# A change to a kernel

A Trainium2 kernel in raw Bass. Each change is traced through the code before it is run; then its result is given, and at the end why.

## The inputs

From the reference program:

~~~python
D_MODEL = 1024
BATCH = 1
SEQ = 1024
DEPTH = 1
HEAD_DIM = 64
FOX_HEADS = 8
FOX_WIDTH = FOX_HEADS * HEAD_DIM
MLSTM_HEADS = 8
MLSTM_QK_DIM = 32
MLSTM_V_DIM = 64
MLSTM_QK_WIDTH = MLSTM_HEADS * MLSTM_QK_DIM
MLSTM_V_WIDTH = MLSTM_HEADS * MLSTM_V_DIM
MIX_WIDTH = FOX_WIDTH + MLSTM_V_WIDTH
CONV_WIDTH = 4
FOX_BLOCK = 128
MLSTM_CHUNK = 64
SPLIT_WIDTHS = (FOX_WIDTH, FOX_WIDTH, FOX_WIDTH, FOX_HEADS,
                MLSTM_QK_WIDTH, MLSTM_QK_WIDTH, MLSTM_V_WIDTH,
                MLSTM_HEADS, MLSTM_HEADS, MLSTM_V_WIDTH)
IN_PROJ_WIDTH = sum(SPLIT_WIDTHS)
N_EXPERTS = 32
TOP_K = 4
D_EXPERT = D_MODEL
SWIGLU_ALPHA = 1.702
SWIGLU_LIMIT = 7.0
MOE_BLOCK = 128
NORM_EPS = 1e-5
kernel_name = "hymba_fox_mlstm_moe_layer"
_drawn_inputs = setup_inputs
def setup_inputs(seed: int = 0) -> dict:
    key = jax.random.key(seed)
    ks = jax.random.split(key, 20)
    n = jax.random.normal
    L = DEPTH
    return {
        "x": n(ks[0], (BATCH, SEQ, D_MODEL), jnp.float32),
        "attn_norm_w": 1.0 + 0.02 * n(ks[1], (L, D_MODEL), jnp.float32),
        "w_in": n(ks[2], (L, D_MODEL, IN_PROJ_WIDTH), jnp.float32) * D_MODEL ** -0.5,
        "fox_f_bias": 3.0 + 0.5 * n(ks[3], (L, FOX_HEADS), jnp.float32),
        "fox_q_norm_w": 1.0 + 0.02 * n(ks[4], (L, HEAD_DIM), jnp.float32),
        "fox_k_norm_w": 1.0 + 0.02 * n(ks[5], (L, HEAD_DIM), jnp.float32),
        "fox_out_norm_w": 1.0 + 0.02 * n(ks[6], (L, FOX_WIDTH), jnp.float32),
        "mlstm_conv_w": 0.5 * n(ks[7], (L, CONV_WIDTH, 2 * MLSTM_QK_WIDTH), jnp.float32),
        "mlstm_i_bias": 0.1 * n(ks[8], (L, MLSTM_HEADS), jnp.float32),
        "mlstm_f_bias": 3.0 + 0.5 * n(ks[9], (L, MLSTM_HEADS), jnp.float32),
        "mlstm_out_norm_w": 1.0 + 0.02 * n(ks[10], (L, MLSTM_V_WIDTH), jnp.float32),
        "w_out": n(ks[11], (L, MIX_WIDTH, D_MODEL), jnp.float32) * MIX_WIDTH ** -0.5,
        "moe_norm_w": 1.0 + 0.02 * n(ks[12], (L, D_MODEL), jnp.float32),
        "router_w": n(ks[13], (L, D_MODEL, N_EXPERTS), jnp.float32) * D_MODEL ** -0.5,
        "router_b": 0.01 * n(ks[14], (L, N_EXPERTS), jnp.float32),
        "expert_w_gate_up": n(ks[15], (L, N_EXPERTS, D_MODEL, 2 * D_EXPERT), jnp.float32) * D_MODEL ** -0.5,
        "expert_b_gate_up": 0.01 * n(ks[16], (L, N_EXPERTS, 2 * D_EXPERT), jnp.float32),
        "expert_w_down": n(ks[17], (L, N_EXPERTS, D_EXPERT, D_MODEL), jnp.float32) * D_EXPERT ** -0.5,
        "expert_b_down": 0.01 * n(ks[18], (L, N_EXPERTS, D_MODEL), jnp.float32),
    }
def setup_inputs(seed=0):
    import zlib
    import numpy as np
    out = dict(_drawn_inputs(seed))
    spreads = {}
    factors = {'mlstm_i_bias': 8.0, 'expert_b_gate_up': 8.0, 'expert_b_down': 8.0}
    for name, (base, spread) in spreads.items():
        noise = np.random.default_rng([zlib.crc32(name.encode()), seed]).standard_normal(out[name].shape)
        drawn = base * np.exp(spread * noise) if base else spread * noise
        out[name] = __import__('jax').numpy.asarray(drawn.astype(out[name].dtype))
    for name, factor in factors.items():
        out[name] = (out[name] * factor).astype(out[name].dtype)
    return out
~~~

## The kernel

This version passes the check below. Parts that the changes do not touch are left out, as marked.

~~~python
import math
import concourse.bass as bass
from concourse import mybir
P = 128
D = 1024
S = 1024
TT = S // P
KT = D // P
H = 8
HD = 64
QK = 32
AUG = HD + 2
SC = 2 * HD
VA = HD + 1
NE = 32
TOPK = 4
CH = 512
# ... lines 18 to 23 left out
NW = 3 * UN
# ... lines 25 to 28 left out
HC = CH // 2
C_FQ, C_FK, C_FV, C_FF, C_MQ, C_MV, C_MI, C_MF, C_MO = 0, 512, 1024, 1536, 1544, 2056, 2568, 2576, 2584
def layer_kernel(nc, A, out):
    f32, f32r, i32, u32 = mybir.dt.float32, mybir.dt.float32r, mybir.dt.int32, mybir.dt.uint32
    ALU, ACT, AX = mybir.AluOpType, mybir.ActivationFunctionType, mybir.AxisListType
    X = AX.X
    base = (nc.sbuf_base + 63) // 64 * 64
    KB = 1024
    A_X = base
# ... lines 38 to 40 left out
    class Region:
        def __init__(self, at, size):
            self.at, self.end = at, at + size
        def take(self, name, shape, dt=f32):
            n = 4
            for d in shape[1:]:
                n *= d
            t = nc.alloc_sbuf_tensor_at(name, shape, dt, offset=self.at)
            self.at += (n + 63) // 64 * 64
            assert self.at <= self.end, name
            return t
# ... lines 52 to 66 left out
    ident = ext.take("ident", [P, P])
    A_CONST = ext.at
    ones = ext.take("ones", [P, P])
    before = ext.take("before", [P, P])
# ... lines 71 to 75 left out
    rmsB = ext.take("rmsB", [P, TT])
    A_TR = ext.at
# ... lines 78 to 104 left out
    R = r1c.take("R", [P, S])
# ... lines 106 to 120 left out
    SR = 3
# ... lines 122 to 138 left out
    ps = [bank_pairs[i // 2][:, (i % 2) * CH:(i % 2 + 1) * CH] for i in range(8)]
    def pair(i, n):
        return bank_pairs[i][:, 0:n]
    def dram(name, shape, dt=f32):
        return nc.dram_tensor(name, shape, dt, kind="Internal").ap()
# ... lines 144 to 159 stand in the diff
        return held[-1]
    def run(stage_):
        held.clear()
        stage_()
        nc.clear_and_free_semaphores(list(held))
        nc.all_engine_barrier(sem_only=True)
    def tok(t):
        return slice(t * P, (t + 1) * P)
    def bc(ap, shape):
        return ap.broadcast_to(shape)
# ... lines 170 to 175 left out
        def link(ins):
            n[0] += 1
            ins.then_inc(s, 1)
            eng.wait_ge(s, n[0])
# ... lines 180 to 230 left out
    def stage12():
# ... lines 232 to 234 left out
        s_ss, s_rstd, s_xn, s_tp, s_hi, s_hT = (sem("s1_" + n) for n in ("ss", "rstd", "xn", "tp", "hi", "hT"))
        s_ghi, s_g = sem("s1_ghi"), sem("s1_g")
        s_raw = [sem(f"s1_raw{q}") for q in range(4)]
        s_whi, s_w, s_wused = sem("s1_whi"), sem("s1_w"), sem("s1_wused")
# ... lines 239 to 242 left out
        s_scaled, s_sent = sem("s1_scaled"), [sem(f"s1_sent{i}") for i in range(SR)]
        s_kraw, s_qraw, s_kaug = [sem("s1_kraw0"), sem("s1_kraw1")], sem("s1_qraw"), sem("s1_kaug")
        s_e, s_ln, s_tr, s_R = (sem("s1_" + n) for n in ("e", "ln", "tr", "R"))
# ... lines 246 to 248 left out
        s_qzero, s_qz, s_uz, s_sel, s_init = s2("qzero"), s2("qz"), s2("uz"), s2("sel"), s2("init")
        s_cv, s_sg, s_qk, s_kt, s_ktok = s2("conv"), s2("sig"), s2("qkt"), s2("kt"), s2("ktok")
        s_mb, s_exin, s_ex = s2("mb"), s2("exin"), s2("ex")
# ... lines 252 to 264 left out
        with nc.Block() as block:
# ... lines 266 to 386 left out
            def _(pool):
# ... lines 388 to 441 left out
                def exponents(t):
                    pool.wait_ge(s_mx[t % 2], 16 * (t // 2 + 1))
                    pool.tensor_tensor(MBC[:, t % 2], bc(causalT[:].unsqueeze(1), [P, H, P]), MBC[:, t % 2], ALU.subtract).then_inc(s_Dm, 1)
# ... lines 445 to 615 left out
            def _(dve):
# ... lines 617 to 663 left out
                def state(t):
                    dve.wait_ge(s_upd, t + 1)
                    for h in range(H):
                        j, g = h % 4, h // 4
                        rows, cols = slice(32 * j, 32 * j + 32), slice(j * VA, (j + 1) * VA)
# ... lines 669 to 781 left out
            def _(pe):
                def group(x, between=None):
# ... lines 784 to 790 left out
                    for k in range(KT):
# ... lines 792 to 795 left out
                        if kind == "qk":
                            c, cols = tok(j // 2), slice((j % 2) * CH, (j % 2 + 1) * CH)
# ... lines 798 to 872 left out
                for g in range(2):
# ... lines 874 to 876 left out
                    cols = slice(g * CH, (g + 1) * CH)
# ... lines 878 to 974 left out
    wb4 = r4.take("wb4", [P, D])
    xr = r4.take("xr", [P, 2, D])
    h2T = r4.take("h2T", [P, KT, P])
    r4x = Region(A_X, 52 * KB)
    WRAW = [r4x.take("WRAW0", [P, KT, CH])]
# ... lines 980 to 985 stand in the diff
    expert = ext.take("expert", [P, SSB + 1])
# ... lines 987 to 1001 stand in the diff
    iotaR = r5.take("iotaR", [P, UN])
    iotaU = r5.take("iotaU", [P, NUM])
    tokid = r5.take("tokid", [P, TT])
    srow = r5.take("srow", [P, 1])
    onesR = r5.take("onesR", [P, P], f32r)
    beforeR = r5.take("beforeR", [P, P], f32r)
    selS = r5.take("selS", [P, TT, NE], f32r)
    selF = r5.take("selF", [P, TT, NE])
    posf = r5.take("posf", [P, TT * TOPK])
    posu = r5.take("posu", [P, TT * TOPK])
    posr = r5.take("posr", [P, TT * TOPK])
    nb = r5.take("nb", [P, NE])
    be = r5.take("be", [P, NE])
# ... lines 1015 to 1025 stand in the diff
    braw = Region(A_X + 60 * KB, 4 * KB).take("braw", [P, 2 * CH])
    sel = Region(A_TR, 4 * KB).take("sel", [P, TT * TOPK, NE])
    r5w = Region(A_X + 64 * KB, 10 * KB)
    oneR = r5w.take("oneR", [P, 2, TOPK, UN])
    tokR = r5w.take("tokR", [P, 2, TOPK, UN], f32r)
    oneU = r5w.take("oneU", [P, 2, TOPK, NUM], f32r)
    prod = Region(A_X + 120 * KB, 4 * KB).take("prod", [P, TT * TOPK, NE])
    G = Region(A_CONST + 2 * P * 4, KB).take("G", [P, TT, NE])
# ... lines 1034 to 1036 left out
    b_gu, b_dn = A["expert_b_gate_up"][0], A["expert_b_down"][0]
# ... lines 1038 to 1047 left out
    yb = r6e.take("yb", [P, 2, CH])
    yl = r6e.take("yl", [P, CH])
# ... lines 1050 to 1068 left out
    s_hi, s_w = nc.alloc_semaphore("s6_hi"), nc.alloc_semaphore("s6_w")
    s_sc = nc.alloc_semaphore("s6_rows_back")
    s_ic, s_xg = nc.alloc_semaphore("s6_ic"), [nc.alloc_semaphore(f"s6_xg{h}") for h in range(2)]
    def load_half(sp, c, e, hf):
        for g in range(2):
            ks = slice(hf * HK + 2 * g, hf * HK + 2 * g + 2)
            if c < GU:
                at = (c % 2) * D + (c // 2) * CH
# ... lines 1077 to 1122 left out
    def stage3():
# ... lines 1124 to 1133 left out
        def s4(n):
            return sem("s4_" + n)
        held.extend([*s_wr[0], *s_wr[1]])
        s_wb, s_rw, s_xr, s_st = s4("wb"), s4("rw"), [s4("x0"), s4("x1")], [s4("st0"), s4("st1")]
        s_sh = [s4("sh0"), s4("sh1")]
        s_whi1, s_wlo, s_pr, s_x1, s_ss, s_rs, s_h2, s_rT, s_h2T, s_l, s_lg = (s4(n) for n in ("hi", "w", "product", "x1d", "ss", "rs", "h2", "T", "h2T", "l", "lg"))
# ... lines 1140 to 1148 stand in the diff
        s_ic0 = s5("first_rows")
        def on_sync(sp):
# ... lines 1151 to 1176 left out
            sp.dma_start(wb4[:], A["moe_norm_w"][0].partition_broadcast(P)).then_inc(s_wb, 16)
            sp.dma_start(xr[:, 0], x2[tok(0), :]).then_inc(s_xr[0], 16)
            sp.wait_ge(s_pv, NU)
            sp.wait_ge(s_T, TURN_OF["out", NHEAD - 1] + 1)
# ... lines 1181 to 1186 stand in the diff
                        sp.wait_ge(s_x1, 2 * (t - 1))
                    sp.dma_start(xr[:, t % 2], x2[tok(t), :]).then_inc(s_xr[t % 2], 16)
# ... lines 1189 to 1192 left out
                if t == TT - 1:
                    sp.wait_ge(s_M, TT)
# ... lines 1195 to 1206 stand in the diff
                sp.wait_ge(s_st[i], 16 * HT)
                sp.wait_ge(s_sh[i], 16 * HT)
        def on_gpsimd(pool):
            link = chain(pool, "s3_pool")
            pool.tensor_copy(causR[:], causal[:])
            pool.tensor_copy(identR[:], ident[:]).then_inc(s_const, 1)
# ... lines 1213 to 1259 left out
            pool.iota(srow[:], pattern=[[1, 1]], base=0, channel_multiplier=1, allow_small_or_imprecise_dtypes=True)
            pool.iota(tokid[:], pattern=[[P, TT]], base=-S, channel_multiplier=1, allow_small_or_imprecise_dtypes=True).then_inc(s_it, 1)
            pool.tensor_copy(onesR[:], ones[:])
            pool.tensor_copy(beforeR[:], before[:]).then_inc(s_on, 1)
            pool.memset(absent[:, 0:1], float(S))
# ... lines 1265 to 1291 stand in the diff
            pool.wait_ge(s_ic0, 1)
            gather(pool, 0)
            pool.wait_ge(s_ix, 4)
# ... lines 1295 to 1300 stand in the diff
            def prepared(t, i):
# ... lines 1302 to 1305 left out
                if i < 2:
                    act.activation(KB_[:, 4 * g:4 * g + 4, tok(t)], src, ACT.Copy).then_inc(s_ta, 1)
# ... lines 1308 to 1360 left out
            for q in range(4):
                act.wait_ge(s_wr[1][q], 16)
                act.activation(WH[:, 1, 2 * q:2 * q + 2], WRAW[1][:, 2 * q:2 * q + 2], ACT.Copy).then_inc(s_whi1, 1)
            def turned_out(t, g):
                act.wait_ge(s_rT, 2 * t + g + 1)
                if t >= 1:
                    act.wait_ge(s_l, t)
                act.activation(h2T[:, 4 * g:4 * g + 4].rearrange("p k c -> p (k c)"), ps[4 + g], ACT.Copy).then_inc(s_h2T, 1)
            def squares_of(t):
# ... lines 1370 to 1382 stand in the diff
                    act.activation(btab[:], braw[:], ACT.Copy).then_inc(s_bt, 1)
                if t == TT - 1:
                    for hf in range(2):
                        act.wait_ge(s_raw[0][hf], 32)
                        split_hi(act, 0, hf)
# ... lines 1388 to 1406 stand in the diff
                    act.wait_ge(s_list, t - 1)
                act.activation(tokR[:, t % 2], oneR[:, t % 2], ACT.Copy, scale=tokid[:, t:t + 1]).then_inc(s_tok_r, 1)
            act.wait_ge(s_ixz, 1)
            act.wait_ge(s_list, TT)
            act.activation(idxall[0:UN, :, 0], ps[7][0:UN, 0:SBMAX + 2], ACT.Identity, bias=absent[0:UN, 0:1]).then_inc(s_ix, 1)
# ... lines 1412 to 1417 stand in the diff
                tokens_hi(act, h, h + 1)
        def on_vector(dve):
# ... lines 1420 to 1470 left out
            for u in range(NU):
# ... lines 1472 to 1482 left out
                if q is not None:
                    dve.wait_ge(s_whi, q + 1)
                    dve.tensor_tensor(WL[:, 0, 2 * q:2 * q + 2], WRAW[0][:, 2 * q:2 * q + 2], WH[:, 0, 2 * q:2 * q + 2].bitcast(f32), ALU.subtract).then_inc(s_wlo0, 1)
            def mixed_lo(t):
                dve.wait_ge(s_mhi, t + 1)
                dve.tensor_tensor(XT[:, t % 2, 1].rearrange("p k c -> p (k c)"), pair(1 if t == 0 else 3, D), XT[:, t % 2, 0].bitcast(f32).rearrange("p k c -> p (k c)"), ALU.subtract).then_inc(s_mlo, 1)
            def route(t):
                dve.wait_ge(s_l, t + 1)
                dve.wait_ge(s_rs, t + 1)
# ... lines 1492 to 1497 stand in the diff
                link(dve.tensor_tensor(sel[:, ks], bc(iotaE[:].unsqueeze(1), [P, TOPK, NE]), bc(ixf[:, ks].unsqueeze(2), [P, TOPK, NE]), ALU.is_equal))
                link(dve.tensor_reduce(selF[:, t], sel[:, ks].rearrange("p k e -> p e k"), X, ALU.add))
                dve.tensor_copy(selS[:, t], selF[:, t]).then_inc(s_sel, 1)
            def residual(t, c):
# ... lines 1502 to 1514 stand in the diff
            for q in range(4):
                dve.wait_ge(s_whi1, q + 1)
                ks = slice(2 * q, 2 * q + 2)
                dve.tensor_tensor(WL[:, 1, ks], WRAW[1][:, ks], WH[:, 1, ks].bitcast(f32), ALU.subtract).then_inc(s_wlo, 1)
# ... lines 1519 to 1521 left out
            dve.wait_ge(s_it, 1)
            dve.tensor_tensor(rw[:], rw[:], bc(wbT[:].unsqueeze(2), [P, KT, NE]), ALU.mult).then_inc(s_rww, 1)
            dve.memset(onesE[:], 1.0)
            link(dve.memset(rowkey[:], -1.0))
            for g in range(4):
# ... lines 1527 to 1532 stand in the diff
                residual(t, 1)
                if t == 1:
# ... lines 1535 to 1540 stand in the diff
                    rows = slice(at, at + NE)
                    dve.tensor_tensor(btab[rows], braw[rows], btab[rows].bitcast(f32), ALU.subtract)
                if t >= 1:
                    route(t - 1)
# ... lines 1545 to 1557 stand in the diff
            link(dve.tensor_scalar(nb[:], nb[:], MAGIC, None, ALU.add))
# ... lines 1559 to 1608 left out
        def on_tensor(pe):
# ... lines 1610 to 1730 left out
            def mixed(t):
# ... lines 1732 to 1735 left out
                if t == HT:
# ... lines 1737 to 1739 left out
                for k in range(KT):
# ... lines 1741 to 1748 stand in the diff
                last.then_inc(s_pr, 1)
            def later_tiles(t):
                pe.wait_ge(s_sel, t + 1)
                n = TT - t
                o = ps[6][:, (t + 1) * NE:(TT + 1) * NE].rearrange("p (a e) -> p a e", e=NE)
                pe.matmul(o, onesR[:], bc(selS[:, t:t + 1], [P, n, NE]), start=t == 0, stop=False)
            def turn(t, g):
# ... lines 1756 to 1764 stand in the diff
                    pe.wait_ge(s_rww, 1)
                for k in range(KT):
                    if k % 4 == 0:
                        pe.wait_ge(s_h2T, 2 * t + k // 4 + 1)
                    last = pe.matmul(ps[4][:, 0:NE], h2T[:, k], rw[:, k], start=k == 0, stop=k == KT - 1)
# ... lines 1770 to 1773 left out
            for t in range(TT):
# ... lines 1775 to 1783 left out
                project(t, 1)
# ... lines 1785 to 1799 stand in the diff
            pe.matmul(ps[6][:, 0:NE], beforeR[:], selS[:, 0], start=False, stop=False)
# ... lines 1801 to 1806 stand in the diff
                for i in range(2):
                    pe.matmul(ps[5][:, 0:TT * NE], onesR[:], selS[:].rearrange("p t e -> p (t e)"), start=True, stop=True)
                pe.wait_ge(s_tok_r, t + 1)
                pe.wait_ge(s_one_u, t + 1)
                for k in range(TOPK):
                    last = pe.matmul(ps[7][0:UN, 0:NUM], tokR[:, t % 2, k], oneU[:, t % 2, k], start=t == 0 and k == 0, stop=t == TT - 1 and k == TOPK - 1)
                last.then_inc(s_list, 1)
            pe.wait_ge(s_diag, 1)
            pe.matmul(ps[2][:, 0:SSB + 1], ones[:], diag[:], start=True, stop=True).then_inc(s_exp, 1)
            pe.wait_ge(s_tab, 1)
            for j in range(3):
                last = pe.matmul(ps[3][0:1, j * UN:j * UN + SSB + 1], entf[:, j:j + 1], ident[:, 0:SSB + 1], start=True, stop=True)
            last.then_inc(s_tb, 1)
            pe.wait_ge(s_ix, 4)
            for h in range(2):
# ... lines 1822 to 1833 stand in the diff
        s_mm, s_ea, s_up = s6("mm"), s6("evict_act"), s6("up")
# ... lines 1835 to 1840 left out
        held.extend([*s_raw[0], *s_raw[1], *s_raw[2], s_hi, s_w, s_ic, s_sc, *s_xg])
# ... lines 1842 to 1851 stand in the diff
            return slice((c - GU) * UN, (c - GU + 1) * UN), slice((NCH - 1 - c) * UN, (NCH - c) * UN)
        def pick(n):
            return n // 8, n % 8 // 4, n % 4
        def superblocks(eng, narrow, wide):
            eng.wait_ge(s_blocks, 2)
            n = eng.value_load(nblk[0:1, 0:1], min_val=1, max_val=SSB)
            with eng.Fori(0, SSB) as s:
                with eng.If(s < n):
                    two = eng.value_load(tab[0:1, bass.ds(s, 1), 2:3], min_val=0, max_val=1)
                    with eng.If(two > 0):
                        wide(s)
                    with eng.Else():
                        narrow(s)
                with eng.Else():
                    eng.nop()
            return n
        def on_sync(sp):
            def wait(s_, value):
                sp.wait_ge(s_, value)
                sp.sem_inc(s_waited, 1)
# ... lines 1872 to 1875 left out
            def weights(s):
                e, en = begin(s)
                for c in range(NCH):
                    wait(s_w, s * N2 + (2 * (c + 2) + 2))
                    load_half(sp, (c + 5) % NCH, e if c == 0 else en, 1)
                    wait(s_w, s * N2 + (2 * (c + 3) + 1))
                    load_half(sp, c, en, 0)
            sp.wait_ge(s_w, 4)
            load(sp, 4, 0)
# ... lines 1885 to 1894 stand in the diff
        def on_gpsimd(pool):
            def wait(s_, value):
                pool.wait_ge(s_, value)
                pool.sem_inc(s_waited, 1)
# ... lines 1899 to 1915 left out
            def main_rows():
                return bass.IndirectOffsetOnAxis(ap=ycur[:, 0:1], axis=0)
            def left_rows():
                return bass.IndirectOffsetOnAxis(ap=ycur[:, 1:2], axis=0)
            def rows_in(s, both):
                fb = pool.value_load(tab[0:1, bass.ds(s, 1), 1:2], min_val=0, max_val=SBMAX - 1)
                wait(s_sc, s * 32 + 32)
# ... lines 1923 to 1932 stand in the diff
                e = pool.value_load(tab[0:1, bass.ds(s, 1), 0:1], min_val=0, max_val=NE - 1)
                wait(s_pg, s * 64 + 64)
# ... lines 1935 to 1944 stand in the diff
                en = begin(s)
                rows_in(s, False)
                wait(s_bu, s + 1)
# ... lines 1948 to 1950 left out
            def wide(s):
                en = begin(s)
                for i in range(G2):
                    if i == G2 // 2:
                        rows_in(s, True)
                    at = (i % 2) * HC
# ... lines 1957 to 1959 left out
                wait(s_bu, s + 1)
# ... lines 1961 to 1965 left out
            columns(0)
# ... lines 1967 to 1976 stand in the diff
                act.activation(A2[:, 4 * a:4 * a + 4, HI[0]], ps[4 + a].rearrange("p (k c) -> p k c", k=4), ACT.Copy, scale=1.0 / ALPHA).then_inc(s_ahi, 4)
            def block_hi(s, i):
                act.wait_ge(s_a, s * G2 + (2 + i + 1))
                act.activation(A2[:, i, HI_ALL], qa[:, (i % 2) * HC:(i % 2) * HC + NW], ACT.Copy, scale=1.0 / ALPHA).then_inc(s_ahi, 1)
# ... lines 1981 to 1993 left out
            def narrow(s):
# ... lines 1995 to 2019 left out
            def wide(s):
# ... lines 2021 to 2023 left out
                for n in range(GN):
                    a, g, j = pick(n)
                    i, at = 4 * a + j, (n % 2) * NW
# ... lines 2027 to 2040 left out
                for c in range(GU, NCH):
                    act.wait_ge(s_mm, s * N4 + (4 * c + 4))
                    kept, moved = of_left(c)
# ... lines 2044 to 2059 stand in the diff
                dve.scalar_tensor_tensor(out=A2[:, 4 * a:4 * a + 4, LO[0]], in0=ps[4 + a].rearrange("p (k c) -> p k c", k=4), scalar=1.0 / ALPHA,
                                         in1=A2[:, 4 * a:4 * a + 4, HI[0]].bitcast(f32), op0=ALU.mult, op1=ALU.subtract).then_inc(s_act, 4)
# ... lines 2062 to 2083 left out
            def narrow(s):
# ... lines 2085 to 2106 left out
            def wide(s):
                for n in range(GN):
                    a, g, j = pick(n)
                    i, at = 4 * a + j, (n % 2) * NW
# ... lines 2111 to 2141 left out
            dve.sem_inc(s_yl, 2)
# ... lines 2143 to 2161 stand in the diff
                pe.wait_ge(s_x, s * 2 + 2)
                pe.sem_inc(s_waited, 1)
                tokens(pe, h)
            def product(s, o, c, left, ks):
                for k in ks:
                    if k % HK == 0:
                        pe.wait_ge(s_w, s * N2 + (2 * c + 1 + k // HK))
# ... lines 2169 to 2186 left out
            def narrow(s):
                begin(s)
                for c in range(NCH):
# ... lines 2190 to 2196 left out
                    if c < GU:
                        biased = bias_in(o, c)
# ... lines 2199 to 2214 left out
            def wide(s):
# ... lines 2216 to 2239 left out
                for c in range(GU, NCH):
# ... lines 2241 to 2250 left out
                    last.then_inc(s_mm, 2)
# ... lines 2252 to 2269 stand in the diff
        sp_b, pool_b, act_b, dve_b, pe_b = stage6()
# ... lines 2271 to 2311 left out
~~~

## The check

Each version is built for the chip and then run in the instruction-level simulator with its race detector on. The run must end, and the outputs must be finite and agree with the reference within bounds. A version can fail by a data race, a semaphore race, a deadlock, NaN or inf, wrong values, a read of memory that it has not written, or a refusal by the build. The simulator fills memory that was never written with NaN and refuses most reads of bytes that still belong to an earlier tile.

## Change 1, to the kernel above

~~~diff
--- before.py
+++ after.py
@@ -144,16 +144,16 @@
     dQ, dK, dC = dram("dQ", [S, 2 * CH]), dram("dK", [S, 2 * CH]), dram("dC", [2, H, S])
     dV, dMV, dMO = dram("dV", [S, CH]), dram("dMV", [S, CH]), dram("dMO", [S, CH])
     dM = dram("dM", [H, S])
-    dX1, dH2 = dram("dX1", [S, D]), dram("dH2", [S, D])
+    dH2 = dram("dH2", [S, D])
     dG = dram("dG", [S, 2 * NE])
     dNone = dram("dNone", [1, UN])
     dH2half = dH2.rearrange("s (a c) -> (s a) c", a=2)
-    dX1half = dX1.rearrange("s (a c) -> (s a) c", a=2)
     dGhalf = dG.rearrange("s (a e) -> (s a) e", a=2)
     x2 = A["x"].rearrange("b s d -> (b s) d")
     w_in = A["w_in"][0].rearrange("(k p) n -> p k n", p=P)
     w_out = A["w_out"][0].rearrange("(k p) n -> p k n", p=P)
     out2 = out.rearrange("b s d -> (b s) d")
+    out_half = out2.rearrange("s (a c) -> (s a) c", a=2)
     held = []
     def sem(name):
         held.append(nc.alloc_semaphore(name))
@@ -980,6 +980,8 @@
     XT = r4x.take("XT", [P, 2, 2, KT, P], f32r)
     WRAW.append(r4x.take("WRAW1", [P, KT, CH]))
     sqr4 = r4x.take("sqr4", [P, D])
+    XB = 4
+    x1 = Region(A_X + 32 * KB, 16 * KB).take("x1", [P, XB, D])
     idxall = ext.take("idxall", [P, SBMAX + 2, 2], u32)
     tab = ext.take("tab", [1, SSB + 1, 3], i32)
     nblk = ext.take("nblk", [1, 1], i32)
@@ -987,15 +989,20 @@
     rowkey = ext.take("rowkey", [P, 2])
     E1 = ext.at
     r4e = Region(E1, left - (E1 - A_E))
-    x1 = r4e.take("x1", [P, 2, D])
     h2 = r4e.take("h2", [P, 2, D])
+    bdr = Region(r4e.at, 4 * KB).take("bdr", [P, D])
+    yd = r4e.take("yd", [P, D])
+    bd3 = r4e.take("bd3", [P, D], f32r)
     rw = r4e.take("rw", [P, KT, NE])
     rb = r4e.take("rb", [P, NE])
     logits = r4e.take("logits", [P, TT, NE])
     NUM = SBMAX + 4
     r5 = Region(A_X + 52 * KB, 12 * KB)
     m8 = r5.take("m8", [P, TT, 8])
-    g4 = r5.take("g4", [P, TT, TOPK])
+    e4 = r5.take("e4", [P, TOPK])
+    negm = r5.take("negm", [P, TT])
+    zsum = r5.take("zsum", [P, TT])
+    G3 = r5.take("G3", [P, 3, NE], f32r)
     ix8 = r5.take("ix8", [P, TT, 8], u32)
     ixf = r5.take("ixf", [P, TT * TOPK])
     iotaE = r5.take("iotaE", [P, NE])
@@ -1015,11 +1022,11 @@
     bs = r5.take("bs", [P, NE])
     le = r5.take("le", [P, NE])
     ns = r5.take("ns", [P, NE])
+    onesE = r5.take("onesE", [P, NE])
+    entf = r5.take("entf", [P, 4])
+    GT = Region(r5.at, 2 * P * 2).take("GT", [P, P], f32r)
     se = r5.take("se", [P, NE])
     hot = r5.take("hot", [P, NE])
-    onesE = r5.take("onesE", [P, NE])
-    entf = r5.take("entf", [P, 4])
-    gsum = r5.take("gsum", [P, TT])
     diag = r5.take("diag", [P, SSB + 1])
     absent = r5.take("absent", [P, 3])
     rank = r5.take("rank", [P, TT, NE])
@@ -1140,9 +1147,10 @@
         s_M, s_mhi, s_mlo, s_rww = s4("M"), s4("mhi"), s4("mlo"), s4("rww")
         def s5(n):
             return sem("s5_" + n)
-        s_it, s_on, s_sel, s_rank, s_one_r, s_tok_r, s_one_u, s_list, s_e = (s5(n) for n in ("iota", "ones", "sel", "rank", "one_r", "tok_r", "one_u", "list", "exp"))
-        s_m, s_tab, s_tb, s_ix, s_ixz = s5("m"), s5("tabs"), s5("tab_rows"), s5("idx"), s5("idx_zero")
-        s_gates, s_G = s5("gates"), s5("gate_matrix")
+        s_it, s_on, s_sel, s_rank, s_one_r, s_tok_r, s_one_u, s_list = (s5(n) for n in ("iota", "ones", "sel", "rank", "one_r", "tok_r", "one_u", "list"))
+        s_tab, s_tb, s_ix, s_ixz = s5("tabs"), s5("tab_rows"), s5("idx"), s5("idx_zero")
+        s_ex, s_zr, s_G, s_gT, s_gt, s_gb, s_yd, s_xo = (s5(n) for n in ("exponents", "inverse_sums", "gates", "gates_turned", "gates_kept", "down_bias", "bias_out", "x1_biased"))
+        s_bd, s_bhi, s_blo = s5("down_rows"), s5("down_hi"), s5("down_lo")
         s_braw, s_diag, s_exp, s_bt, s_bT, s_btT = s5("braw"), s5("diag"), s5("expert"), s5("btable"), s5("bturned"), s5("btT")
         HT = TT // 2
         s_wlo0 = s4("w0")
@@ -1181,6 +1189,11 @@
             sp.dma_start(rw[:], A["router_w"][0].rearrange("(k p) e -> p k e", p=P)).then_inc(s_rw, 16)
             sp.dma_start(wbT[:], A["moe_norm_w"][0].rearrange("(k p) -> p k", p=P), allow_slow_non_contiguous=True).then_inc(s_rw, 16)
             sp.dma_start(rb[:], A["router_b"][0].partition_broadcast(P)).then_inc(s_rw, 16)
+            for g in range(3):
+                sp.dma_start(bdr[NE * g:NE * g + NE], b_dn).then_inc(s_bd, 16)
+            def finished(u):
+                sp.wait_ge(s_xo, u + 1)
+                sp.dma_start(out2[tok(u), :], x1[:, u % XB]).then_inc(s_st[u % 2], 16)
             for t in range(TT + 1):
                 if 1 <= t < TT:
                     if t >= 2:
@@ -1195,12 +1208,14 @@
                     load(sp, 0, 0)
                     load(sp, 1, 0)
                 if t >= 1:
-                    sp.wait_ge(s_x1, 2 * t)
-                    sp.dma_start(dX1[tok(t - 1), :], x1[:, (t - 1) % 2]).then_inc(s_st[(t - 1) % 2], 16)
                     sp.wait_ge(s_h2, t)
                     sp.dma_start(dH2[tok(t - 1), :], h2[:, (t - 1) % 2]).then_inc(s_sh[(t - 1) % 2], 16)
+                if t >= 3:
+                    finished(t - 3)
             sp.wait_ge(s_l, TT)
             load(sp, 2, 0)
+            finished(TT - 2)
+            finished(TT - 1)
             sp.wait_ge(s_w, 2)
             load(sp, 3, 0)
             for i in range(2):
@@ -1265,27 +1280,43 @@
             pool.memset(absent[:, 1:2], float(2 * S))
             pool.memset(absent[:, 2:3], float(2 * S + 1)).then_inc(s_ixz, 1)
             pool.wait_ge(s_wb, 16)
+            def gates(u):
+                pool.wait_ge(s_sel, u + 1)
+                pool.wait_ge(s_zr, u + 1)
+                link(pool.tensor_scalar(G[:, u], G[:, u], zsum[:, u:u + 1], None, ALU.mult))
+                link(pool.tensor_tensor(G[:, u], G[:, u], selF[:, u], ALU.mult))
+                if u >= 1:
+                    pool.wait_ge(s_gT, u)
+                link(pool.tensor_copy(G3[:, 0], G[:, u]))
+                pool.tensor_copy(G3[:, 2], G[:, u])
+                pool.tensor_tensor(G3[:, 1], G[:, u], G3[:, 0].bitcast(f32), ALU.subtract).then_inc(s_G, 1)
+            def biased(u):
+                pool.wait_ge(s_yd, 2 * u + 2)
+                pool.wait_ge(s_rT, 2 * u + 2)
+                if u == TT - 1:
+                    pool.wait_ge(s_h2, TT)
+                pool.tensor_tensor(x1[:, u % XB], x1[:, u % XB], yd[:], ALU.add).then_inc(s_xo, 1)
             for t in range(TT):
                 pool.wait_ge(s_ss, t + 1)
                 r = rmsB[:, t:t + 1]
                 link(inv_root(pool, link, r, r, D))
                 pool.sem_inc(s_rs, 1)
                 if t == TT - 1:
+                    gates(t - 1)
+                    biased(t - 2)
                     continue
                 if t >= 2:
                     pool.wait_ge(s_sh[t % 2], 16 * (t // 2))
-                link(pool.tensor_scalar(h2[:, t % 2], x1[:, t % 2], r, None, ALU.mult))
+                link(pool.tensor_scalar(h2[:, t % 2], x1[:, t % XB], r, None, ALU.mult))
                 pool.tensor_tensor(h2[:, t % 2], h2[:, t % 2], wb4[:], ALU.mult).then_inc(s_h2, 1)
-            pool.wait_ge(s_sel, TT)
-            pool.tensor_tensor(g4[:], m8[:, :, 0:TOPK], bc(m8[:, :, 0:1], [P, TT, TOPK]), ALU.subtract).then_inc(s_m, 1)
-            pool.tensor_tensor(G[:], logits[:], bc(m8[:, :, 0:1], [P, TT, NE]), ALU.subtract).then_inc(s_m, 1)
-            pool.wait_ge(s_e, 2)
-            link(pool.tensor_tensor(G[:], G[:], selF[:], ALU.mult))
-            pool.wait_ge(s_gates, 1)
-            pool.tensor_tensor(G[:], G[:], bc(gsum[:].unsqueeze(2), [P, TT, NE]), ALU.mult).then_inc(s_G, 1)
-            pool.wait_ge(s_G, 1)
+                if t >= 1:
+                    gates(t - 1)
+                if t >= 2:
+                    biased(t - 2)
+            gates(TT - 1)
+            biased(TT - 2)
+            biased(TT - 1)
             for i in range(2):
-                pool.wait_ge(s_st[i], 16 * HT)
                 pool.wait_ge(s_sh[i], 16 * HT)
             pool.wait_ge(s_ix, 2)
             pool.tensor_copy(icur[:, 0:1], idxall[:, 0, 0:1]).then_inc(s_ic0, 1)
@@ -1295,6 +1326,8 @@
             pool.tensor_copy(icur[:, 1:2], idxall[:, 0, 1:2]).then_inc(s_ic, 1)
             pool.wait_ge(s_ic, 1)
             gather(pool, 1)
+            for i in range(2):
+                pool.wait_ge(s_st[i], 16 * HT)
             for j in range(2):
                 pool.dma_start(dG[:, j * NE:(j + 1) * NE].rearrange("(t p) e -> p t e", p=P), G[:]).then_inc(s_sc, 16)
         def on_scalar(act):
@@ -1370,13 +1403,36 @@
                 act.wait_ge(s_x1, 2 * t + 2)
                 if t >= 1:
                     act.wait_ge(s_ss, t)
-                act.activation(sqr4[:], x1[:, t % 2], ACT.Square, accum_out=rmsB[:, t:t + 1]).then_inc(s_ss, 1)
+                act.activation(sqr4[:], x1[:, t % XB], ACT.Square, accum_out=rmsB[:, t:t + 1]).then_inc(s_ss, 1)
+            def exponents(u):
+                act.wait_ge(s_sel, u + 1)
+                act.activation(e4[:], m8[:, u, 0:TOPK], ACT.Exp, bias=negm[:, u:u + 1], accum_out=zsum[:, u:u + 1])
+                act.activation(G[:, u], logits[:, u], ACT.Exp, bias=negm[:, u:u + 1]).then_inc(s_ex, 1)
+            def gates_kept(u):
+                act.wait_ge(s_gT, u + 1)
+                act.activation(GT[0:3 * NE], ps[4][0:3 * NE, P:2 * P], ACT.Copy).then_inc(s_gt, 1)
+            def bias_out(u, c, bank):
+                act.wait_ge(s_gb, 2 * u + c + 1)
+                if c == 0 and u >= 1:
+                    act.wait_ge(s_xo, u)
+                act.activation(yd[:, c * CH:(c + 1) * CH], bank, ACT.Copy).then_inc(s_yd, 1)
             for t in range(TT):
+                if t >= 3:
+                    bias_out(t - 3, 0, ps[5])
+                if t >= 2:
+                    exponents(t - 2)
+                if t >= 3:
+                    bias_out(t - 3, 1, ps[5])
                 if t + 1 < TT:
                     mixed_hi(t + 1)
                 if t >= 1:
                     turned_out(t - 1, 0)
                     turned_out(t - 1, 1)
+                if t >= 2:
+                    gates_kept(t - 2)
+                if t == 1:
+                    act.wait_ge(s_bd, 48)
+                    act.activation(bd3[0:3 * NE], bdr[0:3 * NE], ACT.Copy).then_inc(s_bhi, 1)
                 if t == 2:
                     act.wait_ge(s_bt, 1)
                     act.wait_ge(s_mix, NHEAD)
@@ -1388,19 +1444,25 @@
                     turned_out(t, 0)
                 squares_of(t)
             turned_out(TT - 1, 1)
+            for c in range(2):
+                bias_out(TT - 3, c, ps[c])
+            exponents(TT - 2)
+            gates_kept(TT - 2)
             def split_first(c, hf):
                 act.wait_ge(s_raw[c][hf], 32)
                 split_hi(act, c, hf)
             act.wait_ge(s_pr, 2 * TT)
             split_first(1, 0)
             act.wait_ge(s_bT, 1)
-            act.wait_ge(s_m, 1)
-            act.activation(g4[:], g4[:], ACT.Exp).then_inc(s_e, 1)
-            act.wait_ge(s_m, 2)
+            exponents(TT - 1)
             for q in range(2):
                 act.activation(btT[:, :, 4 * q:4 * q + 4], ps[q][:, 0:8 * NE].rearrange("p (g i e) -> p g i e", g=2, i=4), ACT.Copy).then_inc(s_btT, 1)
-            act.activation(G[:], G[:], ACT.Exp).then_inc(s_e, 1)
+            for c in range(2):
+                bias_out(TT - 2, c, ps[2 + c])
+            gates_kept(TT - 1)
             split_first(1, 1)
+            for c in range(2):
+                bias_out(TT - 1, c, ps[c])
             for t in range(TT):
                 act.wait_ge(s_one_r, t + 1)
                 if t >= 2:
@@ -1412,6 +1474,8 @@
             act.activation(idxall[UN:P, :, 0], ps[7][0:UN, 1:SBMAX + 3], ACT.Identity, bias=absent[0:UN, 0:1]).then_inc(s_ix, 1)
             act.activation(idxall[0:UN, :, 1], ps[7][0:UN, 2:SBMAX + 4], ACT.Identity, scale=2.0, bias=absent[0:UN, 1:2]).then_inc(s_ix, 1)
             act.activation(idxall[UN:P, :, 1], ps[7][0:UN, 2:SBMAX + 4], ACT.Identity, scale=2.0, bias=absent[0:UN, 2:3]).then_inc(s_ix, 1)
+            for i in range(2):
+                act.wait_ge(s_st[i], 16 * HT)
             split_first(2, 0)
             split_first(2, 1)
             for h in range(2):
@@ -1492,6 +1556,7 @@
                 dve.scalar_tensor_tensor(out=logits[:, t], in0=ps[4][:, 0:NE], scalar=rmsB[:, t:t + 1], in1=rb[:], op0=ALU.mult, op1=ALU.add).then_inc(s_lg, 1)
                 dve.wait_ge(s_lg, t + 1)
                 link(dve.max(m8[:, t], logits[:, t]))
+                dve.tensor_scalar(negm[:, t:t + 1], m8[:, t, 0:1], -1.0, None, ALU.mult)
                 link(dve.max_index(ix8[:, t], m8[:, t], logits[:, t]))
                 ks = slice(t * TOPK, (t + 1) * TOPK)
                 link(dve.tensor_copy(ixf[:, ks], ix8[:, t, 0:TOPK]))
@@ -1502,13 +1567,13 @@
                 dve.wait_ge(s_pr, 2 * t + c + 1)
                 if c == 0:
                     dve.wait_ge(s_xr[t % 2], 16 * (t // 2 + 1))
-                if c == 0 and t >= 2:
-                    dve.wait_ge(s_st[t % 2], 16 * (t // 2))
-                    dve.wait_ge(s_ss, t - 1)
-                    dve.wait_ge(s_h2, t - 1)
-                    dve.wait_ge(s_rT, 2 * (t - 1))
+                if c == 0 and t >= XB:
+                    dve.wait_ge(s_st[t % 2], 16 * ((t - XB) // 2 + 1))
                 cols = slice(c * CH, (c + 1) * CH)
-                dve.tensor_tensor(x1[:, t % 2, cols], xr[:, t % 2, cols], ps[2 * (t % 2) + c], ALU.add).then_inc(s_x1, 1)
+                dve.tensor_tensor(x1[:, t % XB, cols], xr[:, t % 2, cols], ps[2 * (t % 2) + c], ALU.add).then_inc(s_x1, 1)
+            def inverse(u):
+                dve.wait_ge(s_ex, u + 1)
+                dve.reciprocal(zsum[:, u:u + 1], zsum[:, u:u + 1]).then_inc(s_zr, 1)
             outputs(NHEAD - 1)
             mixed_lo(0)
             sums(NHEAD - 1)
@@ -1527,6 +1592,8 @@
                 keyed = dve.tensor_scalar(rowkey[32 * g:32 * g + NE, g // 2:g // 2 + 1], srow[32 * g:32 * g + NE], -32.0 * g, None, ALU.add)
             link(keyed)
             for t in range(TT):
+                if t >= 2:
+                    inverse(t - 2)
                 residual(t, 0)
                 if t + 1 < TT:
                     mixed_lo(t + 1)
@@ -1535,6 +1602,10 @@
                     dve.wait_ge(s_braw, 16 * 8)
                     up = braw[:, CH:2 * CH]
                     dve.tensor_scalar(up, up, 1.0, None, ALU.add).then_inc(s_bt, 1)
+                if t == 2:
+                    dve.wait_ge(s_bhi, 1)
+                    low = slice(2 * NE, 3 * NE)
+                    dve.tensor_tensor(bd3[low], bdr[low], bd3[low].bitcast(f32), ALU.subtract).then_inc(s_blo, 1)
                 if t in (3, 4):
                     dve.wait_ge(s_bt, 2)
                     at = 32 if t == 3 else 96
@@ -1545,13 +1616,11 @@
             last = TT - 1
             dve.wait_ge(s_rs, TT)
             dve.wait_ge(s_sh[last % 2], 16 * (last // 2))
-            dve.scalar_tensor_tensor(out=h2[:, last % 2], in0=x1[:, last % 2], scalar=rmsB[:, last:last + 1], in1=wb4[:],
+            dve.scalar_tensor_tensor(out=h2[:, last % 2], in0=x1[:, last % XB], scalar=rmsB[:, last:last + 1], in1=wb4[:],
                                      op0=ALU.mult, op1=ALU.mult).then_inc(s_h2, 1)
+            inverse(TT - 2)
             route(last)
-            dve.wait_ge(s_e, 1)
-            link(dve.tensor_reduce(gsum[:], g4[:], X, ALU.add))
-            link(dve.reciprocal(gsum[:], gsum[:]))
-            dve.tensor_tensor(g4[:], g4[:], bc(gsum[:].unsqueeze(2), [P, TT, TOPK]), ALU.mult).then_inc(s_gates, 1)
+            inverse(TT - 1)
             dve.wait_ge(s_rank, 1)
             totals = ps[6][:, TT * NE:(TT + 1) * NE]
             link(dve.tensor_scalar(nb[:], totals, 1.0 / UN, (UN - 1.0) / (2 * UN), ALU.mult, ALU.add))
@@ -1741,8 +1810,25 @@
                     src = MIX[:, t, k * P:(k + 1) * P] if k < 4 else MY[:, t, (k - 4) * P:(k - 3) * P]
                     last = pe.transpose((ps[2 + k // 4] if t == 0 else ps[6 + k // 4])[:, (k % 4) * P:(k % 4 + 1) * P], src, ident[:])
                 last.then_inc(s_M, 1)
+            def gates_turned(u):
+                pe.wait_ge(s_G, u + 1)
+                pe.transpose(ps[4][0:3 * NE, P:2 * P], G3[:].bitcast(f32).rearrange("p j e -> p (j e)"), ident[:]).then_inc(s_gT, 1)
+            def down_bias(u, c, bank):
+                if c == 0:
+                    pe.wait_ge(s_gt, u + 1)
+                if u == 0 and c == 0:
+                    pe.wait_ge(s_blo, 1)
+                pe.matmul(bank, GT[0:3 * NE], bd3[0:3 * NE, c * CH:(c + 1) * CH], start=True, stop=True).then_inc(s_gb, 1)
             def project(t, c):
                 for k in range(KT):
+                    if c == 0 and t >= 3 and k == 2:
+                        down_bias(t - 3, 0, ps[5])
+                    if c == 0 and t >= 3 and k == 6:
+                        pe.wait_ge(s_yd, 2 * (t - 3) + 1)
+                        down_bias(t - 3, 1, ps[5])
+                    if c == 1 and t >= 2 and k == 4:
+                        pe.wait_ge(s_h2T, 2 * (t - 1) + 1)
+                        gates_turned(t - 2)
                     if t == 0 and c == 1 and k % 2 == 0:
                         pe.wait_ge(s_wlo, k // 2 + 1)
                     last = mm3(pe, ps[2 * (t % 2) + c], XT[:, t % 2, 0, k], XT[:, t % 2, 1, k], WH[:, c, k], WL[:, c, k], k == 0, k == KT - 1)
@@ -1756,9 +1842,13 @@
                 pe.wait_ge(s_x1, 2 * t + g + 1)
                 if t >= 1 and g == 0:
                     pe.wait_ge(s_lg, t)
+                if t >= 2 and g == 0:
+                    pe.wait_ge(s_gt, t - 1)
+                if t >= 2 and g == 1 and t < TT - 1:
+                    pe.wait_ge(s_yd, 2 * (t - 1))
                 for i in range(4):
                     k = 4 * g + i
-                    last = pe.transpose(ps[4 + g][:, i * P:(i + 1) * P], x1[:, t % 2, k * P:(k + 1) * P], ident[:])
+                    last = pe.transpose(ps[4 + g][:, i * P:(i + 1) * P], x1[:, t % XB, k * P:(k + 1) * P], ident[:])
                 last.then_inc(s_rT, 1)
             def router(t):
                 if t == 0:
@@ -1785,15 +1875,22 @@
                 if t >= 1:
                     router(t - 1)
             turn(TT - 1, 0)
+            for c in range(2):
+                down_bias(TT - 3, c, ps[c])
             turn(TT - 1, 1)
+            pe.wait_ge(s_h2T, 2 * (TT - 1) + 1)
+            gates_turned(TT - 2)
             router(TT - 1)
             pe.wait_ge(s_bt, 1)
+            pe.wait_ge(s_yd, 2 * (TT - 2))
             for g in range(2):
                 for i in range(2 * GU):
                     a, j = i // 4, i % 4
                     rows, at = slice(64 * a, 64 * a + NE), g * CH + j * P
                     last = pe.transpose(ps[a][:, (4 * g + i % 4) * NE:(4 * g + i % 4 + 1) * NE], braw[rows, at:at + P], ident[rows, rows])
             last.then_inc(s_bT, 1)
+            for c in range(2):
+                down_bias(TT - 2, c, ps[2 + c])
             pe.wait_ge(s_on, 1)
             for t in range(TT - 1):
                 later_tiles(t)
@@ -1801,6 +1898,10 @@
             pe.matmul(ps[6][:, NE:(TT - 1) * NE], beforeR[:], selS[:, 1:TT - 1].rearrange("p t e -> p (t e)"), start=False, stop=False)
             later_tiles(TT - 1)
             pe.matmul(ps[6][:, (TT - 1) * NE:TT * NE], beforeR[:], selS[:, TT - 1], start=False, stop=True).then_inc(s_rank, 1)
+            gates_turned(TT - 1)
+            pe.wait_ge(s_btT, 2)
+            for c in range(2):
+                down_bias(TT - 1, c, ps[c])
             for i in range(16):
                 pe.matmul(ps[5][:, 0:TT * NE], onesR[:], selS[:].rearrange("p t e -> p (t e)"), start=True, stop=True)
             for t in range(TT):
@@ -1822,12 +1923,6 @@
                 pe.wait_ge(s_xg[h], 16)
                 tokens(pe, h)
         return on_sync, on_gpsimd, on_scalar, on_vector, on_tensor
-    r7 = Region(A_X, 128 * KB)
-    acc = r7.take("acc", [P, TT, D])
-    G3 = r7.take("G3", [P, TT, 3 * NE], f32r)
-    GT = r7.take("GT", [P, S], f32r)
-    bdr = r7.take("bdr", [P, D])
-    bd3 = r7.take("bd3", [P, D], f32r)
     def stage6():
         def s6(n):
             return sem("s6_" + n)
@@ -1842,10 +1937,6 @@
         s_yl, s_ev, s_fo, s_half = s6("left_rows"), s6("rows_out"), s6("folded"), s6("left_half")
         s_yc, s_pg, s_gc = s6("rows_now"), s6("rows_in"), s6("gates_now")
         G2, N2, GN, N4 = 2 * GU, 2 * NCH, 4 * GU, 4 * NCH
-        def s7(n):
-            return sem("s7_" + n)
-        s_x1, s_sent = [s7(f"x{t}") for t in range(TT)], s7("out")
-        s_bd, s_bhi, s_blo, s_g3, s_gT, s_gt, s_yb, s_xb = s7("bias"), s7("bias_hi"), s7("bias_lo"), s7("gates3"), s7("gates_turned"), s7("gates_kept"), s7("y_bias"), s7("x_bias")
         G1 = 2 * G2
         HI_ALL, LEFT = slice(0, NW), slice(P, 2 * P)
         def of_left(c):
@@ -1885,10 +1976,7 @@
             sp.wait_ge(s_w, 5)
             load_half(sp, 5, 0, 0)
             n = superblocks(sp, weights, weights)
-            for t in range(TT):
-                sp.wait_ge(s_xb, t + 1)
-                sp.dma_start(out2[tok(t), :], acc[:, t]).then_inc(s_sent, 16)
-            sp.wait_ge(s_sent, 16 * TT)
+            wait(s_sc, n * 32 + 32)
             for i in range(3):
                 for hf in range(2):
                     wait(s_raw[i][hf], n * 64 + (64 if i < 2 or hf == 0 else 32))
@@ -1923,10 +2011,10 @@
                 pool.tensor_copy(ycur[:], idxall[:, bass.ds(fb, 1)].rearrange("p u a -> p (u a)")).then_inc(s_yc, 1)
                 wait(s_yc, s + 1)
                 pool.indirect_dma_start(gx[:, 0:2].rearrange("p j e -> p (j e)"), None, dG, main_rows(), bounds_check=S - 1, oob_is_err=False).then_inc(s_pg, 16)
-                pool.indirect_dma_start(yb[:].rearrange("p j c -> p (j c)"), None, dX1, main_rows(), bounds_check=S - 1, oob_is_err=False).then_inc(s_pg, 16)
+                pool.indirect_dma_start(yb[:].rearrange("p j c -> p (j c)"), None, out2, main_rows(), bounds_check=S - 1, oob_is_err=False).then_inc(s_pg, 16)
                 pool.indirect_dma_start(gx[:, 2], None, dGhalf, left_rows(), bounds_check=2 * S - 1, oob_is_err=False).then_inc(s_pg, 16)
                 if both:
-                    pool.indirect_dma_start(yl[:], None, dX1half, left_rows(), bounds_check=2 * S - 1, oob_is_err=False).then_inc(s_pg, 16)
+                    pool.indirect_dma_start(yl[:], None, out_half, left_rows(), bounds_check=2 * S - 1, oob_is_err=False).then_inc(s_pg, 16)
                 else:
                     pool.dma_start(none[:], dG[0:1, 0:NE]).then_inc(s_pg, 16)
             def gates_in(s):
@@ -1935,10 +2023,10 @@
                 pool.tensor_copy(gcur[:], gx[:, :, bass.ds(e, 1)].rearrange("p j a -> p (j a)")).then_inc(s_gc, 1)
             def rows_back(s, both):
                 wait(s_ev, s * 2 + 4)
-                pool.indirect_dma_start(dX1, main_rows(), yb[:].rearrange("p j c -> p (j c)"), None, bounds_check=S - 1, oob_is_err=False).then_inc(s_sc, 16)
+                pool.indirect_dma_start(out2, main_rows(), yb[:].rearrange("p j c -> p (j c)"), None, bounds_check=S - 1, oob_is_err=False).then_inc(s_sc, 16)
                 if both:
                     wait(s_yl, s * 2 + 4)
-                    pool.indirect_dma_start(dX1half, left_rows(), yl[:], None, bounds_check=2 * S - 1, oob_is_err=False).then_inc(s_sc, 16)
+                    pool.indirect_dma_start(out_half, left_rows(), yl[:], None, bounds_check=2 * S - 1, oob_is_err=False).then_inc(s_sc, 16)
                 else:
                     pool.dma_start(dNone[:, 0:NE], none[:]).then_inc(s_sc, 16)
             def narrow(s):
@@ -1967,10 +2055,6 @@
             n = superblocks(pool, narrow, wide)
             wait(s_xg[0], n * 16 + 16)
             wait(s_xg[1], n * 16 + 16)
-            wait(s_hi, n * N2 + 6)
-            wait(s_w, n * N2 + 5)
-            for g in range(3):
-                pool.dma_start(bdr[NE * g:NE * g + NE], b_dn).then_inc(s_bd, 16)
         def on_scalar(act):
             def act_hi(s, a):
                 act.wait_ge(s_aT, s * G2 + (a + 1) * 4)
@@ -2044,16 +2128,7 @@
                     act.activation(lo2[kept], ps[2 * (c % 2) + 1][moved], ACT.Copy).then_inc(s_fo, 1)
                     round_next(s, c)
             act.activation(warm[:], onec[:], ACT.Silu).then_inc(s_warm, 1)
-            n = superblocks(act, narrow, wide)
-            act.wait_ge(s_hi, n * N2 + 6)
-            act.wait_ge(s_w, n * N2 + 5)
-            act.wait_ge(s_sc, n * 32 + 32)
-            for t in range(TT):
-                act.dma_start(acc[:, t], dX1[tok(t), :]).then_inc(s_x1[t], 16)
-            act.wait_ge(s_bd, 48)
-            act.activation(bd3[0:3 * NE], bdr[0:3 * NE], ACT.Copy).then_inc(s_bhi, 1)
-            act.wait_ge(s_gT, 1)
-            act.activation(GT[0:3 * NE], pair(3, S)[0:3 * NE], ACT.Copy).then_inc(s_gt, 1)
+            superblocks(act, narrow, wide)
         def on_vector(dve):
             def act_lo(s, a):
                 dve.wait_ge(s_ahi, s * G2 + (a + 1) * 4)
@@ -2143,19 +2218,7 @@
             split_lo(dve, 1, 0, 3)
             split_lo(dve, 1, 1, 4)
             split_lo(dve, 2, 0, 5)
-            n = superblocks(dve, narrow, wide)
-            dve.wait_ge(s_w, n * N2 + 5)
-            dve.tensor_copy(G3[:, :, 0:NE], G[:]).then_inc(s_g3, 1)
-            dve.wait_ge(s_g3, 1)
-            dve.tensor_copy(G3[:, :, 2 * NE:3 * NE], G3[:, :, 0:NE].bitcast(f32)).then_inc(s_g3, 1)
-            dve.tensor_tensor(G3[:, :, NE:2 * NE], G[:], G3[:, :, 0:NE].bitcast(f32), ALU.subtract).then_inc(s_g3, 1)
-            dve.wait_ge(s_bhi, 1)
-            low = slice(2 * NE, 3 * NE)
-            dve.tensor_tensor(bd3[low], bdr[low], bd3[low].bitcast(f32), ALU.subtract).then_inc(s_blo, 1)
-            for t in range(TT):
-                dve.wait_ge(s_x1[t], 16)
-                dve.wait_ge(s_yb, t + 1)
-                dve.tensor_tensor(acc[:, t], acc[:, t], pair(t % 3, D), ALU.add).then_inc(s_xb, 1)
+            superblocks(dve, narrow, wide)
         def on_tensor(pe):
             def next_tokens(h, s):
                 pe.wait_ge(s_xg[h], s * 16 + 32)
@@ -2252,18 +2315,6 @@
                     o = ps[2 * (c % 2) + 1]
                     left_product(o, c, range(KT)).then_inc(s_mm, 2)
             superblocks(pe, narrow, wide)
-            pe.wait_ge(s_g3, 3)
-            for t in range(TT):
-                last = pe.transpose(pair(3, S)[0:3 * NE, tok(t)], G3[:, t].bitcast(f32), ident[:])
-            last.then_inc(s_gT, 1)
-            pe.wait_ge(s_gt, 1)
-            pe.wait_ge(s_blo, 1)
-            for t in range(TT):
-                if t >= 3:
-                    pe.wait_ge(s_xb, t - 2)
-                for j in range(2):
-                    last = pe.matmul(ps[2 * (t % 3) + j], GT[0:3 * NE, tok(t)], bd3[0:3 * NE, j * CH:(j + 1) * CH], start=True, stop=True)
-                last.then_inc(s_yb, 1)
         return on_sync, on_gpsimd, on_scalar, on_vector, on_tensor
     def stage36():
         sp_a, pool_a, act_a, dve_a, pe_a = stage3()
~~~

### Trace

1. Hunks in order.
- dX1 goes; `out2`/`out_half` take its place.
- x1 becomes `[P, 4, D]` at A_X+32 KB.
- r4e holds h2, yd (bdr aliased on it) and bd3.
- r5 gains e4, negm, zsum, G3. GT overlays se, hot, diag.
- Semaphores s_ex, s_zr, s_G, s_gT, s_gt, s_gb, s_yd, s_xo, s_bd, s_bhi and s_blo are created in stage 3.
- Sync: bdr loads and `finished(u)`. Pool: `gates`, `biased`. Scalar: `exponents`, `gates_kept`, `bias_out`. Vector: negm, `inverse`, residual waits. Tensor: `gates_turned` (bank 4), `down_bias` (banks 5, 0/1, 2/3).
- Stage 6 loses the whole final phase; Sync gains a s_sc wait.

2. Does x1 hit live bytes? In r4x, WRAW0 is 0-16 KB, XT 16-32, WRAW1 32-48, sqr4 48-52, so x1 lies on WRAW1. Its Scalar reads are covered by `dve.wait_ge(s_whi1, q + 1)`. Vector's own reads come before its first `residual(0, 0)`, with `link(dve.memset(rowkey...))` between. Closed.

3. x1 slot reuse. `residual(4, 0)` overwrites tile 0 after s_st[0] >= 16. Could `finished(2)` feed that count? It needs s_xo 3, from `biased(2)` at Pool t=4, after s_ss 5, after residual 4. So it comes later. t=5 needs s_st[1] 16, t=6 needs 32, t=7 needs 32; finished(4) and finished(5) likewise follow. s_xo itself follows s_ss, Pool's h2 read and `s_rT, 2 * u + 2`, so the removed waits are replaced. Tile 7's h2 is read by Vector; `if u == TT - 1: pool.wait_ge(s_h2, TT)` covers it.

4. r4e: 8+8 KB became 8+4+4 KB. yd is first written by bias_out(0,0), after s_gb 1, after `pe.wait_ge(s_blo, 1)`, so bdr has been read by Scalar and Vector. bdr's load follows rw's load; earlier owners of those bytes are in omitted lines. yd reuse: c=0 waits `s_xo, u`.

5. r5 space: with SBMAX 128 and SSB+1 at most 64, the takes sum to about 8 KB of 12 KB. GT needs 128*4 = 512 bytes and its Region has 512. se 128 + hot 128 + diag. absent is set early and read late as a bias: is it under GT? It starts at 256 + round64(4(SSB+1)). With units of 64 rows and three per superblock, 4096 rows over 32 experts give 32 + floor(4064/192) = 53, so diag takes 256 bytes and absent begins at 512, just outside. SSB's own line is omitted.

6. When are se, hot, diag written against GT for u=7? Those Vector lines are omitted. Scalar makes tokR only after bias_out(7), so anything Vector writes after the one-hot loop is safe. An earlier write cannot be excluded or shown. onesE, set early, was moved clear.

7. First trips. route(0) at Vector t=1 gives s_sel 1; Scalar t=2 exponents(0) gives s_ex 1; Vector t=2 inverse(0) gives s_zr 1; Pool t=1 gates(0) gives s_G 1; Tensor project(2,1) k=4 gives s_gT 1; Scalar gates_kept(0) gives s_gt 1; project(3,0) k=2 gives s_gb 1; Scalar t=3 gives s_yd 1, met at k=6; s_yd 2 lets Pool t=2 do biased(0); Sync t=3 finished(0). xr tile 3 was requested before that wait. No cycle.

8. Middle, t=5. Scalar's bias_out(2,0) needs s_gb 5 and s_xo 2 (Pool t=3). Pool t=3 needed s_zr 3, Vector t=4 top, s_ex 3 from Scalar t=4. Sync t=6 finished(3) needs Pool t=5 and s_zr 5 from Vector t=6 top, before residual(6); residual(7) then gets its 32. Runs.

9. Tail. turn(7,0) needs s_gt 6, Scalar t=7. down_bias(5) in banks 0/1 follows `s_x1` 15, so residual 6 has read them. gates_turned(6) needs s_G 7: s_rs 8 is raised before gates(6), and inverse(6) gets s_ex 7 after bias_out(5). Table transposes wait s_yd 12. down_bias(6) uses banks 2/3 after s_x1 16. gates(7) needs s_ex 8, after s_bT 1, which Tensor has already issued. down_bias(7) waits s_btT 2. Bank 2's later diag matmul follows s_tok_r, after bias_out(6). Terminates.

10. Bank 5: turn(t,1) waits `s_yd, 2 * (t - 1)`, exactly the two bias halves of iteration t+1. The preceding turn's data was consumed before router, which waits s_h2T.

11. Bank 4 bytes: turn(t,0) waits s_gt t-1, and gates_turned waits h2T for the turn's eviction. But does router(t-1) into columns 0:32 wait for Scalar's read of columns 128:256? It waits only s_h2T, and gates_kept(t-2) follows turned_out(t-1,1). Bytes differ, but the bank is shared. The Trainium skill's PSUM page says different columns of one bank still collide. In the loop, twelve 512-column products (k=4..7) separate the transpose from router. In the tail, router(7) directly follows gates_turned(6), with eight small products. Vector's logits read may still meet Scalar's read there. This stays open: an ordering gap on the bank, with no byte overlap.

12. Arithmetic. zsum sums exp of the top four less the maximum; G = exp * inverse * selF. G3 is hi, lo, hi against bd3 hi, hi, lo: three product terms. K=96, N=512, one bank, float32r written as such. G overlays bytes after `before`, now written from t=2; causR was copied at stage 3's start. The owners' other uses are in omitted lines.

13. DRAM. Pool waits both s_st to 64 before the dG sends and row gathers on out2. Each superblock waits s_sc s*32+32. Sync ends on s_sc n*32+32, covering the last scatter. The G read by dG follows linked writes. Removed Pool waits on s_hi/s_w only guarded bdr's load. s_waited's totals change; no printed line waits on it.

14. Scalar waits s_st before `split_first(2, 0)`, consistent with a high part over 32-48 KB. load 2's target is omitted. gather(0) follows biased(7), hence yd and bd3 reads, and s_sh.

15. Weighing: counts, slots and tail close. The riskiest access is router(7) in bank 4 beside gates_kept(6); only byte-disjointness and timing help it. Next is GT over se/hot. For x1, `dve.wait_ge(s_st[t % 2], ...)` closes reuse. The forecast is a pass, with a race as the main alternative.

Verdict before the run: it passes the check (chance of passing: 66 in 100).

### Result

The version failed with a data race.

~~~text
PsumBankConflict: PSUM bank conflict (core 0): Activation READ(banks4_5) and the earlier PE WRITE(banks4_5) both use PSUM bank 4, partitions 0-31, and nothing orders them: the earlier instruction is PE instruction #2350 and engine Activation is only synchronized with PE instructions through #2334.
Prior Instruction I-8395 :  PE Matmult out=[dt.float32@banks4_5_set:[[1024, 128], [1, 32]]] in=[dt.float32@rw_149_set+96:[[256, 128], [1, 32]], dt.float32@h2T_134_set+384:[[1024, 128], [1, 128]]] start_tensor_calc=False stop_tensor_calc=False tile_size=(128, 128) tile_position=(0, 0) 
Current Instruction I-5472 : ACT Activation wait:S[s5_gates_turned]>=1 out=[dt.float32r@GT_178_set:[[128, 96], [1, 128]]] in=[dt.float32@banks4_5_set+128:[[1024, 96], [1, 128]], 0, 1, 0] func=ActivationFunctionType.Copy  update:S[s5_gates_kept]++1
~~~

## Trying a fix

Step 11 found this bank-4 gap. PE #2350 is `router(1)` at k=3 (h2T+384), sixteen products past the transpose at #2334; Activation I-5472 is `gates_kept(0)`. `router(t)` must wait for `s_gt` to reach t, in the loop and the tail alike.

~~~diff
--- before.py
+++ after.py
@@ -1854,4 +1854,6 @@
                 if t == 0:
                     pe.wait_ge(s_rww, 1)
+                if t >= 1:
+                    pe.wait_ge(s_gt, t)
                 for k in range(KT):
                     if k % 4 == 0:
~~~

`gates_kept(t - 1)` now ends before `router(t)` writes bank 4, so Vector's later logits read is ordered too. Its transpose is already issued, and Scalar reaches it after evictions that the router awaits anyway; in the tail its bias evictions and exponents need only earlier Tensor work. No cycle appears. The remaining risk is a hidden second fault, chiefly `GT` over `se` and `hot`, or `G` over bytes whose other uses are left out. Chance of passing: 82 in 100.

The patched version passed the check.

The check found no further fault behind this one; the patched version was not run on a chip. The wait cures the fault and keeps the whole change. It gives up the overlap of `router(t)` with `gates_kept(t - 1)`. One phrase of the forecast is false: "need only earlier Tensor work". In the tail `bias_out(5, 0)` also waits for `s_xo` from Pool, and `exponents(6)` for `s_sel` from Vector.

## Why change 1 failed

The rule is the one on the PSUM page of the Trainium skill: accesses by two engines to one bank and quadrant must be ordered. That page reports error 1004 and wrong reads even for disjoint columns, so a chip would be harmed when the two overlap.

Before the change, Scalar's reads of bank 4 in this loop were the evictions in `turned_out`, and the router's waits on `s_h2T` ordered its products after them. `gates_kept` adds a read that those waits do not count.

The trace in hindsight. Step 11 found the right bank and pair, then dismissed the loop because "twelve 512-column products (k=4..7) separate the transpose from router". That is elapsed time on one engine, not an order between two. `gates_kept(t - 2)` stands behind `turned_out(t - 1, 1)` on Scalar, and `router(t - 1)` waits for that same eviction at k = 4. That eviction therefore puts neither side before the other, and the reported product, k = 3, does not even wait for it.

The step also kept the tail as "an ordering gap on the bank, with no byte overlap", just after stating that different columns still collide. Step 15 then leaned on "byte-disjointness and timing" and forecast a pass. By the cited page neither closes the gap.

The other worry in step 11, Vector's logits read beside Scalar's read, has the same root. It is gone from the patched version, where the logits read follows a router that starts after `gates_kept`. The overlay of `GT` on `se` and `hot` in step 6 is unchanged there, and the check passed with it.

To carry over. When a change puts a second, column-disjoint use into a PSUM bank, check that a semaphore orders every access by one engine against every access by another in the same quadrants. Neither disjoint bytes nor long work in between closes that question.
